# A change to a kernel

A Trainium2 kernel in raw Bass. Each change is traced through the code before it is run; then its result is given, and at the end why.

## The inputs

From the reference program:

~~~python
D_MODEL = 1024
BATCH = 1
SEQ = 128
DEPTH = 2
DEC_BATCH = 1
DEC_SEQ = 256
PAST_LEN = 128
GRID_W = 64
N_MIXERS = 2
N_RWKV_LAYERS = (DEPTH + 1) // 2
N_NA_LAYERS = DEPTH // 2
HEAD_DIM = 64
N_HEADS = D_MODEL // HEAD_DIM
DECAY_LORA = 64
ICLR_LORA = 64
GATE_LORA = 128
WIN_ROWS = 8
WIN_COLS = 16
N_GROUPS = 4
EXPERTS_PER_GROUP = 4
N_EXPERTS = N_GROUPS * EXPERTS_PER_GROUP
TOP_K_IN_GROUP = 2
D_EXPERT = 256
N_MOD = 6
NORM_EPS = 1e-6
GN_EPS = 64e-5
ATTN_BLOCK = 128
kernel_name = 'bidir_rwkv7_natten_hmoe_step'
~~~

The reference program's inputs, by name, type and shape:

~~~text
x_prompt: float32 [1, 128, 1024]
x_sample: float32 [1, 256, 1024]
c: float32 [1, 1024]
state_rwkv: float32 [1, 1, 2, 16, 64, 64]
cache_na_k: float32 [1, 1, 128, 16, 64]
cache_na_v: float32 [1, 1, 128, 16, 64]
c_ctx: float32 [1024]
norm_mix: float32 [2, 1024]
norm_ffn: float32 [2, 1024]
ada_w: float32 [2, 1024, 6144]
ada_b: float32 [2, 6144]
rwkv_mu: float32 [1, 6, 1024]
rwkv_w_r: float32 [1, 1024, 1024]
rwkv_w_k: float32 [1, 1024, 1024]
rwkv_w_v: float32 [1, 1024, 1024]
rwkv_w_o: float32 [1, 1024, 1024]
rwkv_w0: float32 [1, 2, 1024]
rwkv_w1: float32 [1, 2, 1024, 64]
rwkv_w2: float32 [1, 2, 64, 1024]
rwkv_a0: float32 [1, 2, 1024]
rwkv_a1: float32 [1, 2, 1024, 64]
rwkv_a2: float32 [1, 2, 64, 1024]
rwkv_g1: float32 [1, 1024, 128]
rwkv_g2: float32 [1, 128, 1024]
rwkv_k_k: float32 [1, 1024]
rwkv_k_a: float32 [1, 1024]
rwkv_r_k: float32 [1, 16, 64]
rwkv_lnx_g: float32 [1, 1024]
rwkv_lnx_b: float32 [1, 1024]
na_w_qkv: float32 [1, 1024, 3072]
na_w_o: float32 [1, 1024, 1024]
na_rpb: float32 [1, 16, 15, 31]
moe_w_grp: float32 [2, 1024, 4]
moe_b_grp: float32 [2, 4]
moe_w_exp: float32 [2, 1024, 16]
moe_b_exp: float32 [2, 16]
moe_w1: float32 [2, 16, 1024, 256]
moe_w3: float32 [2, 16, 1024, 256]
moe_w2: float32 [2, 16, 256, 1024]
final_norm: float32 [1024]
~~~

## The kernel

This version passes the check below. Parts that the changes do not touch are left out, as marked.

~~~python
from contextlib import ExitStack
import numpy as np
import concourse.bass as bass
from concourse import mybir
F32 = mybir.dt.float32
BF16 = mybir.dt.bfloat16
I32 = mybir.dt.int32
ALU = mybir.AluOpType
ACT = mybir.ActivationFunctionType
AX = mybir.AxisListType
P = 128
D = 1024
DC = D // P
CTX, LAT = 128, 256
T = CTX + LAT
NT = T // P
H, HD = 16, 64
NS = 6
PIECE = 2048
NE, DE = 16, 256
# ... lines 21 to 31 left out
EPS, GN_EPS = 1e-6, 64e-5
GRID, ROWS = 64, LAT // 64
WIN_C = 16
BIG = 1e30
V_NMIX, V_NFFN, V_FIN, V_C, V_CCTX, V_MU, V_KK, V_KA, V_RK = 0, 16, 32, 40, 48, 56, 104, 112, 120
# ... lines 37 to 39 left out
S_Y, S_PF, S_PB, S_AF, S_AB, S_R, S_K, S_V, S_NKK = range(9)
# ... lines 41 to 43 left out
    same = (s[:, None] // HD) == (s[None, :] // HD)
# ... lines 45 to 86 left out
class Kernel:
    def __init__(self, nc, a, ctx):
# ... lines 89 to 93 left out
        sb = self.sb
        self.slab = sb("slab", [P, NSLAB, SLAB])
        self.ring = sb("ring", [P, NS, PIECE])
        self.ws = sb("ws", [P, 2 * 4864])
        self.ident = sb("ident", [P, P])
        self.mean = sb("mean", [P, P])
        self.vec = sb("vec", [P, NV])
# ... lines 101 to 106 stand in the diff
        self.ep0 = sb("ep0", [P, 2, DC, NT])
        self.epe = sb("epe", [P, 2, DC, NT])
        self.headsum = sb("headsum", [P, DC, H])
        self.causal = sb("causal", [P, 2, 2, P], BF16)
        self.level = sb("level", [P, 2, len(LEVELS), HD], BF16)
        self.lower = sb("lower", [P, 256])
        self.ones16 = self.slab[:, S_NKK, 0:88].bitcast(BF16)
        spare = self.slab[:, S_K:S_NKK + 1, DC * T:SLAB].bitcast(I32)
# ... lines 115 to 117 left out
        self.psum = ctx.enter_context(nc.psum_tensor("psum", [P, 8, 512], F32))
        self.side = [self.slab[:, i, D:D + PIECE] for i in (S_PB, S_AF, S_K, S_V, S_NKK, S_PF)]
        self.side_in = nc.alloc_semaphore(name="side_in")
        self.ring_in = [nc.alloc_semaphore(name=f"ring_in{i}") for i in range(NS)]
        self.phase_sems = []
        self.ada_in = [nc.alloc_semaphore(name=f"ada_in{i}") for i in range(4)]
    def sb(self, name, shape, dt=F32):
        return self.ctx.enter_context(self.nc.sbuf_tensor(name, shape, dt))
    def sem(self, name):
        self.phase_sems.append(self.nc.alloc_semaphore(name=name))
        return self.phase_sems[-1]
    def block(self):
        def run(body):
            with self.nc.Block() as block:
                body(block)
            self.nc.clear_and_free_semaphores(self.phase_sems)
            self.nc.all_engine_barrier()
            self.phase_sems = []
        return run
    def act3(self, s):
        return self.slab[:, s, 0:DC * T].rearrange("p (c t) -> p c t", c=DC)
# ... lines 139 to 146 left out
    def whole(src, parts=DC):
# ... lines 148 to 184 left out
def load_piece(k, eng, n, first=0):
    if n >= len(k.plan) or k.plan[n] is None:
        return
    slot, before = n % NS, n - NS
    while before >= first and k.plan[before] is None and before not in k.used:
        before -= NS
    if before >= first and before in k.used:
        sem, value = k.used[before]
        eng.wait_ge(sem, value)
    for dst, src in k.plan[n](slot):
        eng.dma_start(dst, src).then_inc(k.ring_in[slot], 16)
def load_side(k, eng, layer, pieces):
    for i in pieces:
        name, e = (("moe_w1", "moe_w3", "moe_w2")[i // 2], PAIR[SIDE][i % 2])
        eng.dma_start(k.side[i], k.a[name][layer][e].rearrange("(p c) n -> p (c n)", p=P)).then_inc(k.side_in, 16)
def take_piece(k, eng, n):
    eng.wait_ge(k.ring_in[n % NS], k.arrival[n])
    return k.ring[:, n % NS, :]
def prefetch(k, eng, first, last):
    for n in range(first + NS, last + NS):
        load_piece(k, eng, n, first)
def piece_cols(w):
    return w.rearrange("p (c n) -> p c n", c=DC)
def load_tokens(k, eng, dst, sem):
    eng.dma_start(dst[:, 0, :], k.a["x_prompt"][0]).then_inc(sem, 16)
    eng.dma_start(dst[:, 1:NT, :], k.a["x_sample"][0].rearrange("(n p) d -> p n d", p=P)).then_inc(sem, 16)
def phase_inputs(k):
# ... lines 212 to 214 left out
    sig_c, masks_in = k.sem("sig_c"), k.sem("masks_in")
# ... lines 216 to 222 left out
    def _(block):
        @block.sync
        def _(sp):
            sp.dma_start(k.ident[:], a["c_ident"]).then_inc(consts_in, 16)
            rvecs = [("norm_mix", 0, 16), ("norm_ffn", 16, 16), ("final_norm", 32, 8), ("c", 40, 8), ("c_ctx", 48, 8),
                     ("rwkv_mu", 56, 48), ("rwkv_k_k", 104, 8), ("rwkv_k_a", 112, 8), ("rwkv_r_k", 120, 8)]
            for n, at, m in rvecs:
                sp.dma_start(rows[0][at:at + m, :], flat(a[n])).then_inc(vec_in, 16)
            for n, at, m in (("rwkv_w0", 0, 16), ("rwkv_a0", 16, 16), ("rwkv_lnx_g", 32, 8), ("rwkv_lnx_b", 40, 8)):
                sp.dma_start(rows[1][at:at + m, :], flat(a[n])).then_inc(vec_in, 16)
            sp.dma_start(rows[2], flat(a["ada_b"])).then_inc(vec_in, 16)
            for n in range(pieces):
                load_piece(k, sp, n)
        @block.scalar
        def _(act):
            load_tokens(k, act, xt, x_in)
            act.dma_start(k.mean[:], a["c_mean"]).then_inc(masks_in, 16)
# ... lines 240 to 245 left out
            c2 = k.vec[:, V_C:V_C + 16].rearrange("p (s c) -> p c s", s=2)
            nc.scalar.activation(k.silu_c[:, :, 0:1], c2[:, :, 1:2], ACT.Silu).then_inc(sig_c, 1)
            nc.scalar.activation(k.silu_c[:, :, 1:2], c2[:, :, 0:1], ACT.Silu).then_inc(sig_c, 1)
            act.wait_ge(x_t, 4)
            nc.scalar.copy(x3[:, 4:8, :], k.psum[:, 4:8, 0:T]).then_inc(x_half, 1)
# ... lines 251 to 256 stand in the diff
        @block.tensor
        def _(pe):
            pe.wait_ge(consts_in, 16)
            pe.wait_ge(vec_in, 16 * 14)
            at = 0
            for r in rows:
                n = r.shape[0]
                last = nc.tensor.transpose(vp[:, at:at + n], r, k.ident[0:n, 0:n])
                at += n
# ... lines 266 to 274 left out
        def _(dve):
            dve.wait_ge(vec_t, 1)
            nc.vector.tensor_copy(k.vec[:], vp).then_inc(vec_ok, 1)
            dve.wait_ge(vec_ok, 1)
            nc.vector.tensor_scalar(k.omka[:], k.vec[:, V_KA:V_KA + 8], -1.0, 1.0, ALU.mult, ALU.add).then_inc(x_half, 1)
            dve.wait_ge(x_t, 8)
            nc.vector.tensor_copy(x3[:, 0:4, :], k.psum[:, 0:4, 0:T]).then_inc(x_half, 1)
def flat(ap):
    names = "abcdef"[:len(ap.shape)]
    s = " ".join(names)
# ... lines 285 to 290 stand in the diff
    k.taken += DC
# ... lines 292 to 297 stand in the diff
        def _(pe):
            for c in range(DC):
                w = take_piece(k, pe, first + c)
                for g in range(4):
                    last = nc.tensor.matmul(k.psum[32 * g:32 * g + 32, 0, :], k.silu_c[:, c, :], w[:, 512 * g:512 * g + 512],
# ... lines 303 to 384 stand in the diff
    k.taken += 14
    mixed = k.sem("mixed")
    proj, read_out = k.sem("proj"), k.sem("proj_read")
    step = k.sem("shift_step")
    h, dx = k.act3(S_PF), k.act3(S_PB)
    mix = [k.act3(S_AF), k.act3(S_AB)]
    r3, k3, v3 = k.act3(S_R), k.act3(S_K), k.tok3(S_V)
    t1, t2 = k.ws[:, 0:T], k.ws[:, T:2 * T]
    zeros, zero_ok, zero_out = k.slab[:, S_NKK, 0:512], k.sem("zero_ok"), k.sem("zero_out")
# ... lines 394 to 397 left out
    def _(block):
        @block.vector
        def _(dve):
            n = 0
            for t0, t1_ in ((0, CTX), (CTX, T)):
                nc.vector.tensor_tensor(dx[:, :, t0 + 1:t1_ - 1], h[:, :, t0:t1_ - 2], h[:, :, t0 + 2:t1_], ALU.add).then_inc(step, 1)
                nc.vector.tensor_copy(dx[:, :, t0:t0 + 1], h[:, :, t0 + 1:t0 + 2]).then_inc(step, 1)
# ... lines 405 to 417 left out
        def _(pe):
# ... lines 419 to 443 left out
            for j in range(4):
                w = piece_cols(take_piece(k, pe, first + 10 + j))
# ... lines 446 to 452 left out
                    last.then_inc(proj, 1)
                    o += 1
# ... lines 455 to 460 stand in the diff
            nc.gpsimd.memset(zeros, 0.0).then_inc(zero_ok, 1)
        @block.scalar
        def _(act):
# ... lines 464 to 469 left out
            nc.scalar.activation(t1, bank(0)[:, 0:T], ACT.Tanh).then_inc(read_out, 1)
# ... lines 471 to 475 left out
            for dst in (r3, k3):
                for c in range(DC):
                    act.wait_ge(proj, o + 1)
                    nc.scalar.copy(dst[:, c, :], bank(o)[:, 0:T]).then_inc(read_out, 1)
# ... lines 480 to 486 left out
def phase_rwkv_rates(k):
    nc = k.nc
    first = k.taken
# ... lines 490 to 495 left out
    t1, t2 = k.ws[:, 0:T], k.ws[:, T:2 * T]
    reset = k.ws[:, 768:768 + NT * (P + 1)]
    cast = k.ws[0:H, 1160:1160 + D].rearrange("h (c p) -> h c p", c=DC)
    norm2, norm, inverse = (k.ws[0:H, 2200 + T * i:2200 + T * i + T] for i in range(3))
    mid = [k.ws[:, 3356 + 24 * d:3356 + 24 * d + 24] for d in range(2)]
    state = k.ws[0:HD, 3410:3410 + 2 * D]
    k3, kk, sq = k.act3(S_K), k.act3(S_NKK), k.act3(S_AF)
# ... lines 503 to 506 left out
    def _(block):
# ... lines 508 to 542 left out
        def _(sp):
            sp.dma_start(reset, k.a["c_reset"]).then_inc(consts2, 16)
            sp.dma_start(k.ws[0:H, 1160:1160 + D], k.a["c_headcast"]).then_inc(consts2, 16)
            sp.dma_start(state.rearrange("i (e h j) -> i e h j", e=2, h=H),
                         k.a["state_rwkv"][0, 0].rearrange("e h i j -> i e h j")).then_inc(state_in, 16)
            for i in range(4):
                load_ada(k, sp, i)
            prefetch(k, sp, first, first + 1)
        @block.scalar
        def _(act):
# ... lines 553 to 564 left out
            for d in range(2):
                dst = k.act3((S_AF, S_AB)[d])
                for c in range(DC):
                    act.wait_ge(z_done, 16 + 8 * d + c + 1)
                    nc.scalar.activation(dst[:, c, :], z_bank(d, c), ACT.Sigmoid,
                                         bias=k.vec[:, V_A0 + 8 * d + c:V_A0 + 8 * d + c + 1]).then_inc(z_read, 1)
# ... lines 571 to 609 left out
ADA = [(0, j) for j in range(4, 12)] + [(1, j) for j in range(12)]
ADA_SLOTS = (5, 0, 1, 2)
def load_ada(k, eng, i):
    n, half = divmod(i, 2)
    layer, j = ADA[n]
    src = k.a["ada_w"][layer].rearrange("(c p) n -> p c n", p=P)[:, 4 * half:4 * half + 4, 512 * j:512 * j + 512]
    eng.dma_start(k.ring[:, ADA_SLOTS[i % 4], :].rearrange("p (c n) -> p c n", c=4), src).then_inc(k.ada_in[i % 4], 16)
def phase_scan(k):
# ... lines 618 to 634 left out
    def at(step, q, per, local):
# ... lines 636 to 639 left out
        step, q = (step, q + 1) if q < 3 else (step + 1, 0)
# ... lines 641 to 644 left out
    class Dir:
        def __init__(self, d):
# ... lines 647 to 691 left out
    def _(block):
# ... lines 693 to 878 left out
        def _(act):
            def exps(d, q, n, odd, which):
# ... lines 881 to 884 left out
                for i in which:
                    dst, sign = ((ar[:, :, 0, :], -1), (ar[:, :, 1, :], -1), (kb[:, 0, :, :], 1))[i]
# ... lines 887 to 905 left out
            def mod_copy(r):
                for n, o in blocks(r):
                    layer, j = ADA[n]
# ... lines 909 to 950 left out
        def _(dve):
# ... lines 952 to 977 left out
            def masked(r, d, i):
# ... lines 979 to 981 left out
                dst = (b.ab, b.ak)[i].rearrange("p e c g t -> p (e c) g t")
# ... lines 983 to 1053 left out
            bias = k.vec[:, V_ADAB + 16:V_ADAB + 96].unsqueeze(2).to_broadcast([P, 80, 2])
# ... lines 1055 to 1117 left out
        def _(sp):
# ... lines 1119 to 1151 left out
            for step, q in ROUNDS:
# ... lines 1153 to 1160 left out
                if step == 0:
                    for d, b in enumerate(D2):
                        sp.wait_ge(s_copied[d], q + 1)
                        dst = new[d][4 * q:4 * q + 4].rearrange("(c e) i j -> e i c j", e=2)
                        for e in range(2):
                            sp.dma_start(dst[e], b.s_ctx[64 * e:64 * e + 64]).then_inc(s_out[d], 16)
# ... lines 1167 to 1171 left out
def residual(k, dve, x, c, acc, gate_at, sem):
    for s, (t0, t1) in enumerate(((0, CTX), (CTX, T))):
        k.nc.vector.scalar_tensor_tensor(x[:, c, t0:t1], acc[:, t0:t1], k.mod[:, gate_at + c, s:s + 1], x[:, c, t0:t1],
                                         ALU.mult, ALU.add).then_inc(sem, 1)
def phase_rwkv_out(k):
    nc = k.nc
    first = k.taken
    k.taken += 13
    names = ("block_in", "cast_in", "x_in2", "rates_sum", "bonus_a", "bonus_b", "bonus_t", "mean_done", "less_mean", "y_squared",
             "var_done", "var_eps", "var_root", "rstd_ok", "bonus_done", "bonus_read", "vt_done", "bonus_ok", "rs_done", "y_scaled",
             "y_affine", "y_bonus", "g_done", "y_gated", "x_turned", "x_read", "o_done", "o_read", "omka2_ok")
    (block_in, cast_in, x_in, rates_sum, bonus_a, bonus_b, bonus_t, mean_done, less_mean, y_squared, var_done, var_eps, var_root,
     rstd_ok, bonus_done, bonus_read, vt_done, bonus_ok, rs_done, y_scaled, y_affine, y_bonus, g_done, y_gated, x_turned, x_read,
     o_done, o_read, omka2_ok) = (k.sem("post_" + n) for n in names)
    ones = k.ws[:, 0:P]
    cast = k.ws[0:H, 1160:1160 + D].rearrange("h (c p) -> h c p", c=DC)
# ... lines 1188 to 1193 stand in the diff
        @block.tensor
        def _(pe):
            pe.wait_ge(block_in, 16)
# ... lines 1197 to 1216 left out
            for c in range(DC):
                if c >= 2:
                    pe.wait_ge(x_read, c - 1)
# ... lines 1220 to 1227 left out
            for c in range(DC):
# ... lines 1229 to 1232 left out
                nc.tensor.matmul(k.psum[:, c % 2, 0:T], cast[:, c, :], rstd, start=True, stop=True).then_inc(rs_done, 1)
                if c >= 2:
                    pe.wait_ge(y_gated, c - 1)
                nc.tensor.matmul(k.psum[:, (7, 2)[c % 2], 0:T], g2[:, P * c:P * c + P], k.sgate[:], start=True, stop=True).then_inc(g_done, 1)
            k.used[first] = (g_done, 8)
            for o in range(DC):
                if o % 2 == 0:
                    w = piece_cols(take_piece(k, pe, first + 1 + o // 2))
                if o < 2:
                    pe.wait_ge(bonus_ok, 8)
                else:
                    pe.wait_ge(o_read, 2 * (o - 1))
                for c in range(DC):
                    pe.wait_ge(y_gated, c + 1)
                    last = nc.tensor.matmul(k.psum[:, 5 + o % 2, 0:T], w[:, c, P * (o % 2):P * (o % 2) + P], y[:, c, :],
# ... lines 1248 to 1264 stand in the diff
                act.wait_ge(less_mean, c + 1)
                nc.scalar.activation(sq[:, c, :], y[:, c, :], ACT.Square).then_inc(y_squared, 1)
                act.wait_ge(bonus_done, c + 1)
# ... lines 1268 to 1270 left out
            nc.scalar.activation(root, var, ACT.Sqrt).then_inc(var_root, 1)
            for c in range(DC):
                act.wait_ge(x_turned, c + 1)
                nc.scalar.copy(x[:, c, :], k.psum[:, 3 + c % 2, 0:T]).then_inc(x_read, 1)
            for c in range(DC):
# ... lines 1276 to 1281 stand in the diff
            dve.wait_ge(omka2_ok, 1)
            for c in range(DC):
                dve.wait_ge(mean_done, c + 1)
                nc.vector.scalar_tensor_tensor(y[:, c, :], k.psum[:, c % 2, 0:T], -1.0 / HD, y[:, c, :], ALU.mult, ALU.add).then_inc(less_mean, 1)
                dve.wait_ge(rates_sum, c // 2 + 1)
                nc.vector.tensor_scalar(tb[:, c, :], tb[:, c, :], k.vec[:, V_KA + c:V_KA + c + 1], omka2[:, c:c + 1],
# ... lines 1288 to 1291 left out
                nc.vector.scalar_tensor_tensor(tb[:, c, :], r3[:, c, :], k.vec[:, V_RK + c:V_RK + c + 1], tb[:, c, :],
# ... lines 1293 to 1300 left out
            nc.vector.reciprocal(rstd, root).then_inc(rstd_ok, 1)
            for c in range(DC + 1):
# ... lines 1303 to 1305 left out
                if c:
                    b = c - 1
                    dve.wait_ge(y_affine, b + 1)
                    nc.vector.tensor_tensor(y[:, b, :], y[:, b, :], af[:, b, :], ALU.add).then_inc(y_bonus, 1)
                    dve.wait_ge(g_done, b + 1)
# ... lines 1311 to 1319 stand in the diff
    for n, lo, hi in (("grp", 0, 4), ("exp", 4, 20)):
        eng.dma_start(w[:, :, lo:hi], a["moe_w_" + n][layer].rearrange("(c p) n -> p c n", p=P)).then_inc(sem, 16)
        eng.dma_start(bias[:, lo:hi], a["moe_b_" + n][layer].partition_broadcast(P)).then_inc(sem, 16)
    eng.dma_start(k.ws[:, 180:192], a["c_order"]).then_inc(sem, 16)
    eng.dma_start(k.ws[:, 1024:1024 + P + 2 * NT + THRESHOLDS + 2 * PAIRS], a["c_count"]).then_inc(sem, 16)
def phase_router(k, layer, h_slab):
# ... lines 1326 to 1328 left out
    logit_done, step, exps, rows_turned, rows_read, rows_out, chosen, ranked, placed, listed = (
        k.sem(f"router{layer}_{n}") for n in names)
    h, rows = k.act3(h_slab), k.tok3(S_R)
    w = k.ws[:, 0:DC * 20].rearrange("p (c n) -> p c n", c=DC)
    bias, order = k.ws[:, 160:180], k.ws[:, 180:192].rearrange("p (n j) -> p n j", n=NT)
# ... lines 1334 to 1337 left out
    at = [192]
# ... lines 1339 to 1349 left out
    at[0] = 1200
    pick = buf(2, NT, NE)
    rank, high, blk, pos, part = (buf(NT, NE) for _ in range(5))
    over, over_sum, over_at, flags = buf(NE), buf(NE), buf(NE), buf(OVER, NE)
# ... lines 1354 to 1362 left out
    def _(block):
        @block.sync
        def _(sp):
            load_side(k, sp, layer, range(5, 6))
            for n in range(NT):
                sp.wait_ge(rows_read, 2 * n + 2)
                sp.dma_start(a["h_rows"][P * n:P * n + P, :], rows[:, n, :]).then_inc(rows_out, 16)
            sp.wait_ge(rows_out, 16 * NT)
# ... lines 1371 to 1399 left out
        def _(act):
            for i in range(2 * NT):
                act.wait_ge(rows_turned, i + 1)
                nc.scalar.copy(rows[:, i // 2, :].rearrange("t (c p) -> t p c", c=DC)[:, 64 * (i % 2):64 * (i % 2) + 64, :],
                               k.psum[:, 3 + i % 4, :].rearrange("t (p c) -> t p c", c=DC)).then_inc(rows_read, 1)
            act.wait_ge(step, 3)
            nc.scalar.activation(gexp, rel, ACT.Exp).then_inc(exps, 1)
            act.wait_ge(step, SECOND)
            nc.scalar.activation(e2, m2, ACT.Exp).then_inc(exps, 1)
        @block.gpsimd
        def _(pool):
            nc.gpsimd.memset(ones, 1.0).then_inc(chosen, 1)
        @block.vector
        def _(dve):
# ... lines 1414 to 1446 left out
            total = k.psum[:, 7, 3 * NE:4 * NE]
# ... lines 1448 to 1494 left out
def phase_moe(k, layer):
    nc, a = k.nc, k.a
    first = k.taken
# ... lines 1498 to 1533 left out
    def _(block):
        @block.tensor
        def _(pe):
# ... lines 1537 to 1559 left out
            def flip(s):
# ... lines 1561 to 1564 left out
                for f in range(2):
                    at = 256 * (s % 2) + P * f
# ... lines 1567 to 1591 left out
        def _(sp):
            prefetch(k, sp, first, first + len(ringed))
# ... lines 1594 to 1653 left out
        def _(dve):
            for s in range(PAIRS):
# ... lines 1656 to 1665 left out
                nc.vector.tensor_copy(turned_hid[s % 2].rearrange("q (f s) -> q f s", f=2)[:, :, 0:n],
                                      k.psum[:, 4, 256 * (s % 2):256 * (s % 2) + 256].rearrange("q (f s) -> q f s", f=2)[:, :, 0:n]).then_inc(flip_ok, 1)
                dve.wait_ge(y_done, 2 * s + 2)
# ... lines 1669 to 1680 stand in the diff
        @block.sync
        def _(sp):
            for n in range(NT):
                for i in range(2):
                    sp.dma_start(got[i][:, n, :], a["y_rows"][T * i + P * n:T * i + P * n + P, :]).then_inc(fetched[n], 16)
        @block.tensor
        def _(pe):
            for n in range(NT):
                pe.wait_ge(summed, n + 1)
                for c in range(DC):
# ... lines 1691 to 1696 stand in the diff
                dve.wait_ge(fetched[n], 32)
                nc.vector.tensor_scalar(got[0][:, n, :], got[0][:, n, :], weight[:, 0, n:n + 1], None, ALU.mult).then_inc(weighed, 1)
                dve.wait_ge(weighed, n + 1)
                nc.vector.scalar_tensor_tensor(got[1][:, n, :], got[1][:, n, :], weight[:, 1, n:n + 1], got[0][:, n, :],
                                               ALU.mult, ALU.add).then_inc(summed, 1)
# ... lines 1702 to 1707 stand in the diff
    k.taken += 12
    proj, read_out, kt_done, kt_ok, stored = (k.sem("qkv_" + n) for n in ("done", "read", "kt_done", "kt_ok", "stored"))
    padded, rpb_in, pad_out, cap_in, bias_in, capped = (
# ... lines 1711 to 1713 left out
    h, q3, k3, v3 = k.act3(S_Y), k.act3(S_PF), k.act3(S_PB), k.tok3(S_V)
# ... lines 1715 to 1719 left out
    bias = slabs[:, 0:H * 6 * GRID].rearrange("p (h e n) -> p h e n", h=H, e=6)
# ... lines 1721 to 1725 left out
    def _(block):
# ... lines 1727 to 1753 left out
        def _(sp):
            sp.dma_start(k_tok, a["cache_na_k"][0, 0].rearrange("t h d -> t (h d)")).then_inc(ctx_in, 16)
            sp.dma_start(v_tok, a["cache_na_v"][0, 0].rearrange("t h d -> t (h d)")).then_inc(ctx_in, 16)
            prefetch(k, sp, first, first + 12)
            sp.wait_ge(kt_ok, 1)
            sp.dma_start(a["new_k"][0, 0].rearrange("t h d -> t (h d)"), new_k).then_inc(stored, 16)
            sp.wait_ge(read_out, 28)
            sp.dma_start(a["new_v"][0, 0].rearrange("t h d -> t (h d)"), v3[:, 0, :]).then_inc(stored, 16)
            sp.wait_ge(stored, 32)
        @block.scalar
        def _(act):
# ... lines 1765 to 1770 left out
            for half in range(2):
                for e in range(6):
                    row = e + 5 - half
                    src = bass.AP(tensor=a["scratch"].tensor, offset=row * P, ap=[[1, GRID], [15 * P, H], [1, GRID]])
                    act.dma_start(bias[64 * half:64 * half + 64, :, e, :], src).then_inc(bias_in, 16)
            for o in range(28):
                act.wait_ge(proj, o + 1)
                if o < 8:
                    nc.scalar.mul(q3[:, o, CTX:T].rearrange("p (r n) -> p r n", n=GRID),
                                  bank(o)[:, CTX:T].rearrange("p (r n) -> p r n", n=GRID)[:, :, ::-1], HD ** -0.5).then_inc(q_lat, 1)
                    nc.scalar.mul(q3[:, o, 0:CTX], bank(o)[:, 0:CTX], HD ** -0.5).then_inc(read_out, 1)
# ... lines 1782 to 1787 left out
        def _(dve):
            nc.vector.memset(k.ws[0:H, 1024:1024 + 15 * P], 0.0).then_inc(padded, 1)
            dve.wait_ge(kt_done, 1)
            nc.vector.tensor_copy(new_k.rearrange("p (b n) -> p b n", b=2), k.psum[:, 6:8, :]).then_inc(kt_ok, 1)
            dve.wait_ge(bias_in, 192)
            dve.wait_ge(cap_in, 16)
            for g in range(4):
                part = bias[:, 4 * g:4 * g + 4].rearrange("p h e n -> p (h e) n")
                nc.vector.tensor_tensor(part, part, cap.unsqueeze(1).to_broadcast([P, 24, GRID]), ALU.min).then_inc(capped, 1)
            dve.wait_ge(kc_done, 1)
            nc.vector.tensor_copy(kc.rearrange("p c t -> p (c t)").rearrange("p (b n) -> p b n", b=2), k.psum[:, 6:8, :]).then_inc(kc_ok, 1)
def phase_attention(k):
# ... lines 1800 to 1804 left out
    bias = slabs[:, 0:H * 6 * GRID].rearrange("p (h n) -> p h n", h=H)
    v_ctx = k.slab[:, S_NKK, D:2 * D]
    kc = k.slab[:, S_NKK, 2 * D:3 * D].rearrange("p (c t) -> p c t", c=DC)
    LK = LAT + CTX
    UNITS = [(0, 0), (1, 0), (0, 1), (1, 1)]
    CTX_TOP, SELF_TOP = (0, 2, 4, 5), (1, 3)
    EXPS = 2 * len(UNITS) + 2
    def probs(c, e, t):
        at = 1792 * (c % 3) + LK * (2 * e + t)
        return k.ws[:, at:at + LK]
    def probs_ctx(c, e):
        at = 1792 * (c % 3) + 4 * LK + CTX * e
        return k.ws[:, at:at + CTX]
    PT, LAG = 3 * 1792, 2
    def turned(c, e, j):
        at = PT + 1792 * (c % 2) + (1024 * e + 256 * j)
        return k.ws[:, at:at + 256]
    def turned_ctx(c, e):
        at = PT + 1792 * (c % 2) + 768 + 128 * e
# ... lines 1824 to 1830 left out
    def _(block):
# ... lines 1832 to 1892 left out
        def _(pool):
            for c in range(DC):
                pool.wait_ge(sum_ok, 2 * c + 2)
                inverse = stats(c, 26, 6)
                for e in range(2):
                    for t in range(2):
                        p = probs(c, e, t)
                        nc.gpsimd.tensor_scalar(p, p, inverse[:, 2 * t + e:2 * t + e + 1], None, ALU.mult).then_inc(p_ok, 1)
                    if e == 0:
                        for h in range(2):
                            p = probs_ctx(c, h)
                            nc.gpsimd.tensor_scalar(p, p, inverse[:, 4 + h:5 + h], None, ALU.mult).then_inc(p_ok, 1)
        @block.scalar
        def _(act):
            def exps(c, u):
# ... lines 1908 to 1916 left out
                if t == 0:
                    nc.scalar.activation(probs_ctx(c, e), score_bank(e, 0)[:, LK:LK + CTX], ACT.Exp,
                                         bias=stats(c, SELF_TOP[e], 1), accum_out=stats(c, 24 + e, 1)).then_inc(e_ok, 1)
            def turn_out(c, e):
# ... lines 1921 to 1923 left out
                if e == 0:
                    at = PT + 1792 * (c % 2) + 512
                    nc.scalar.copy(k.ws[:, at:at + 512], k.psum[:, 5, :]).then_inc(pt_act, 1)
# ... lines 1927 to 1935 left out
        def _(dve):
            def ctx_maxima(c, t):
                dve.wait_ge(s_done, 2 * c + t + 1)
                if t == 0:
                    src, dst = k.psum[:, 0:2, LAT:LAT + 2 * CTX].rearrange("p e (g n) -> p e g n", g=2), stats(c, 0, 4)
                    dst = dst.rearrange("p (e g) -> p e g", e=2)
                else:
                    src, dst = k.psum[:, 2:4, LAT:LK], stats(c, 4, 2)
                nc.vector.tensor_reduce(dst, src, AX.X, ALU.max, negate=True).then_inc(ctx_max, 1)
# ... lines 1945 to 1952 left out
            def turn_out(c, e):
# ... lines 1954 to 1956 left out
                at = PT + 1792 * (c % 2) + 1024 * e
                nc.vector.tensor_copy(k.ws[:, at:at + 512], k.psum[:, 4, :]).then_inc(pt_dve, 1)
            def sums(c):
# ... lines 1960 to 1962 left out
                nc.vector.reciprocal(stats(c, 26, 6), stats(c, 20, 6)).then_inc(sum_ok, 1)
            def put(c):
# ... lines 1965 to 1968 left out
                nc.vector.tensor_copy(ot[:, c, 0:CTX], o[:, LAT:LK]).then_inc(o_ok, 1)
            for c in range(DC + LAG):
# ... lines 1971 to 1977 left out
                if c < DC:
                    sums(c)
                if c >= LAG:
                    put(c - LAG)
def phase_na_out(k):
    nc = k.nc
    first = k.taken
# ... lines 1985 to 1990 stand in the diff
        def _(pe):
            for m in range(DC):
                if m % 2 == 0:
                    w = piece_cols(take_piece(k, pe, first + m // 2))
                if m >= 4:
                    pe.wait_ge(added, 2 * (m - 3))
                for c in range(DC):
                    last = nc.tensor.matmul(k.psum[:, 4 + m % 4, 0:T], w[:, c, P * (m % 2):P * (m % 2) + P], ot[:, c, :],
# ... lines 1999 to 2012 stand in the diff
    y, out = k.act3(y_slab), k.tok3(out_slab)
    @k.block()
    def _(block):
        @block.tensor
        def _(pe):
            for n in range(NT):
                for g in range(2):
                    for c in range(4):
                        last = nc.tensor.transpose(k.psum[:, 2 * n + g, P * c:P * c + P], y[:, 4 * g + c, P * n:P * n + P], k.ident[:])
                    last.then_inc(turned, 1)
        @block.vector
        def _(dve):
            for n in range(NT):
                for g in range(2):
                    dve.wait_ge(turned, 2 * n + g + 1)
                    nc.vector.tensor_copy(out[:, n, 512 * g:512 * g + 512], k.psum[:, 2 * n + g, :]).then_inc(read_out, 1)
        @block.sync
        def _(sp):
            for n in range(NT):
                sp.wait_ge(read_out, 2 * n + 2)
                dst = k.a["y_prompt"][0] if n == 0 else k.a["y_sample"][0, P * (n - 1):P * n, :]
                sp.dma_start(dst, out[:, n, :]).then_inc(stored, 16)
            sp.wait_ge(stored, 48)
# ... lines 2036 to 2040 left out
OUTPUTS = [("y_prompt", (1, CTX, D)), ("y_sample", (1, LAT, D)), ("new_state", (1, 1, 2, H, HD, HD)),
           ("new_k", (1, 1, CTX, H, HD)), ("new_v", (1, 1, CTX, H, HD))]
def program(nc, a, ctx):
    k = Kernel(nc, a, ctx)
    add_pieces(k)
# ... lines 2046 to 2069 stand in the diff
        s()
    return k
def kernel(**inputs):
# ... lines 2073 to 2091 left out
~~~

## The check

Each version is built for the chip and then run in the instruction-level simulator with its race detector on. The run must end, and the outputs must be finite and agree with the reference within bounds. A version can fail by a data race, a semaphore race, a deadlock, NaN or inf, wrong values, a read of memory that it has not written, or a refusal by the build. The simulator fills memory that was never written with NaN and refuses most reads of bytes that still belong to an earlier tile. The race detector takes semaphore waits and drains, with what follows from them, as order. Queue order serves between TensorE's matmuls and transposes, except in the row-tile case below; on another engine it does not order a compute instruction's write after an earlier compute instruction's read, whatever the distance. It also counts as data races, when nothing orders them, two engines on one PSUM bank and 32-partition quadrant, reads included; two matmuls from different row tiles of one tiling mode into one bank and quadrant; and two Pool instructions in which different Q7 cores both read or both write the same 16 partitions, the cores being counted from each operand's start partition. A wait on an engine's compute instruction covers its earlier compute instructions. Most reads of SBUF or PSUM bytes last written under another tensor's name are refused, padding included.

## Change 1, to the kernel above

~~~diff
--- before.py
+++ after.py
@@ -101,6 +101,7 @@
         self.mod = sb("mod", [P, 96, 2])
         self.silu_c = sb("silu_c", [P, DC, 32])
         self.sel = sb("sel", [P, 2])
+        self.eps = sb("eps", [P, 1])
         self.omka = sb("omka", [P, DC])
         self.sgate = sb("sgate", [P, T])
         self.s0t = sb("s0t", [P, 2, DC, HD])
@@ -251,6 +252,7 @@
         @block.gpsimd
         def _(pool):
             nc.gpsimd.memset(k.silu_c[:, :, 2:32], 0.0).then_inc(sig_c, 1)
+            nc.gpsimd.memset(k.eps[:], EPS).then_inc(sig_c, 1)
             pool.wait_ge(masks_in, 96)
             nc.gpsimd.tensor_copy(k.causal[:].rearrange("p d k t -> p (d k t)"), masks[:, 0:4 * P]).then_inc(sig_c, 1)
             nc.gpsimd.tensor_copy(k.level[:].rearrange("p d l t -> p (d l t)"), masks[:, 4 * P:]).then_inc(sig_c, 1)
@@ -285,6 +287,85 @@
     if len(ap.shape) > 1:
         ap = ap.rearrange(f"{s} -> ({s})")
     return ap.rearrange("(r q) -> r q", q=P)
+class Norm:
+    ACT_PART, POOL_PART, DVE_PART = (0, 1, 3, 4, 6), (2, 5), (7,)
+    SQ = 5000
+    def __init__(self, k, name, x_slab, h_slab, tmp_slab, v_gain, mod_at, banks):
+        self.k, self.mod_at = k, mod_at
+        names = ("squared", "added", "summed", "rooted", "inverted", "spread", "scaled", "gained", "moved")
+        (self.squared, self.added, self.summed, self.rooted, self.inverted, self.spread, self.scaled, self.gained, self.moved) = (
+            k.sem(f"{name}_{n}") for n in names)
+        self.x, self.h, self.tmp = k.act3(x_slab), k.act3(h_slab), k.act3(tmp_slab)
+        self.gain = k.vec[:, v_gain:v_gain + DC]
+        self.ms, self.rstd = k.psum[:, banks[0], 0:NT], k.psum[:, banks[1], 0:T]
+        at = self.SQ
+        self.total, self.sq = k.ws[:, at:at + T], [k.ws[:, at + T * (i + 1):at + T * (i + 2)] for i in range(2)]
+        at += 3 * T
+        self.root, self.inverse = k.ws[:, at:at + NT], k.ws[:, at + 4:at + 4 + NT]
+        self.warm = k.ws[:, at + 8:at + 9]
+        self.gs = k.ws[:, at + 16:at + 32].rearrange("p (c s) -> p c s", s=2)
+    def square(self, act, c):
+        dst = self.total if c == 0 else self.sq[c % 2]
+        if c >= 3:
+            act.wait_ge(self.added, c - 2)
+        self.k.nc.scalar.activation(dst, self.x[:, c, :], ACT.Square).then_inc(self.squared, 1)
+    def add(self, dve, c):
+        dve.wait_ge(self.squared, c + 1)
+        if c > 1:
+            dve.wait_ge(self.added, c - 1)
+        self.k.nc.vector.tensor_tensor(self.total, self.total, self.sq[c % 2], ALU.add).then_inc(self.added, 1)
+    def mean_of_total(self, pe):
+        pe.wait_ge(self.added, DC - 1)
+        for n in range(NT):
+            last = self.k.nc.tensor.matmul(self.ms[:, n:n + 1], self.total[:, P * n:P * n + P], self.k.mean[:, 0:1],
+                                           start=True, stop=True)
+        last.then_inc(self.summed, 1)
+    def mean_of(self, c, squares):
+        for n in range(NT):
+            last = self.k.nc.tensor.matmul(self.ms[:, n:n + 1], squares[:, P * n:P * n + P], self.k.mean[:, 0:1],
+                                           start=c == 0 and n == 0, stop=c == DC - 1 and n == NT - 1)
+        last.then_inc(self.summed, 1)
+    def warm_root(self):
+        self.k.nc.scalar.activation(self.warm, self.k.eps[:], ACT.Sqrt).then_inc(self.moved, 1)
+    def take_root(self, act, sums):
+        act.wait_ge(self.summed, sums)
+        self.k.nc.scalar.activation(self.root, self.ms, ACT.Sqrt, bias=self.k.eps[:]).then_inc(self.rooted, 1)
+    def invert(self, dve):
+        dve.wait_ge(self.rooted, 1)
+        self.k.nc.vector.reciprocal(self.inverse, self.root).then_inc(self.inverted, 1)
+    def broadcast(self, pe):
+        pe.wait_ge(self.inverted, 1)
+        for n in range(NT):
+            last = self.k.nc.tensor.matmul(self.rstd[:, P * n:P * n + P], self.inverse[:, n:n + 1].to_broadcast([P, P]), self.k.ident[:],
+                                           start=True, stop=True)
+        last.then_inc(self.spread, 1)
+    def scale(self, dve):
+        dve.wait_ge(self.spread, 1)
+        for c in range(DC):
+            self.k.nc.vector.tensor_tensor(self.tmp[:, c, :], self.x[:, c, :], self.rstd, ALU.mult).then_inc(self.scaled, 1)
+    def gains(self):
+        at = self.mod_at + DC
+        self.k.nc.vector.scalar_tensor_tensor(self.gs, self.k.mod[:, at:at + DC, :], 1.0,
+                                              self.gain.unsqueeze(2).to_broadcast([P, DC, 2]), ALU.add, ALU.mult).then_inc(self.gained, 1)
+    def shift_act(self, act):
+        act.wait_ge(self.gained, 1)
+        for c in self.ACT_PART:
+            act.wait_ge(self.scaled, c + 1)
+            for s, (t0, t1) in enumerate(((0, CTX), (CTX, T))):
+                self.k.nc.scalar.activation(self.h[:, c, t0:t1], self.tmp[:, c, t0:t1], ACT.Identity,
+                                            bias=self.k.mod[:, self.mod_at + c, s:s + 1], scale=self.gs[:, c, s:s + 1]).then_inc(self.moved, 1)
+    def shift_on(self, eng, ops, part):
+        eng.wait_ge(self.gained, 1)
+        for c in part:
+            eng.wait_ge(self.scaled, c + 1)
+            for s, (t0, t1) in enumerate(((0, CTX), (CTX, T))):
+                ops.tensor_scalar(self.h[:, c, t0:t1], self.tmp[:, c, t0:t1], self.gs[:, c, s:s + 1],
+                                  self.k.mod[:, self.mod_at + c, s:s + 1], ALU.mult, ALU.add).then_inc(self.moved, 1)
+    def scale_final(self, dve):
+        dve.wait_ge(self.spread, 1)
+        for c in range(DC):
+            self.k.nc.vector.scalar_tensor_tensor(self.h[:, c, :], self.x[:, c, :], self.gain[:, c:c + 1], self.rstd,
+                                                  ALU.mult, ALU.mult).then_inc(self.scaled, 1)
 def phase_ada(k):
     nc = k.nc
     first = k.taken
@@ -292,6 +373,8 @@
     multiplied, copied, turned, added = (k.sem(f"ada_{n}") for n in ("multiplied", "copied", "turned", "added"))
     rows = k.ws[:, 0:512]
     acc = k.psum[:, 1, :].rearrange("p (t g x) -> p g t x", t=4, g=4)[:, :, :, 0:2]
+    norm = Norm(k, "mix0", S_Y, S_PF, S_NKK, V_NMIX, 0, (2, 3))
+    squares = k.act3(S_AF)
     @k.block()
     def _(block):
         @block.tensor
@@ -303,82 +386,42 @@
                                             start=c == 0, stop=c == DC - 1)
                 last.then_inc(multiplied, 1)
                 k.used[first + c] = (multiplied, c + 1)
+                if c == 2:
+                    for o in range(DC):
+                        pe.wait_ge(norm.squared, o // 2 + 1)
+                        norm.mean_of(o, squares[:, o, :])
+                if c == 4:
+                    norm.broadcast(pe)
             pe.wait_ge(copied, 1)
             for t in range(4):
                 last = nc.tensor.transpose(k.psum[:, 1, P * t:P * t + P], rows[:, P * t:P * t + P], k.ident[:])
             last.then_inc(turned, 1)
         @block.sync
         def _(sp):
-            prefetch(k, sp, first, first + DC)
+            prefetch(k, sp, first, first + DC - 2)
         @block.scalar
         def _(act):
+            norm.warm_root()
+            for g in range(4):
+                nc.scalar.activation(squares[:, 2 * g:2 * g + 2, :], norm.x[:, 2 * g:2 * g + 2, :], ACT.Square).then_inc(norm.squared, 1)
+            norm.take_root(act, DC)
             act.wait_ge(multiplied, DC)
             nc.scalar.copy(rows, k.psum[:, 0, :]).then_inc(copied, 1)
+            norm.shift_act(act)
+        @block.gpsimd
+        def _(pool):
+            norm.shift_on(pool, nc.gpsimd, Norm.POOL_PART)
         @block.vector
         def _(dve):
+            norm.invert(dve)
+            norm.scale(dve)
             dve.wait_ge(turned, 1)
             bias = k.vec[:, V_ADAB:V_ADAB + 16].rearrange("p (g t) -> p g t", g=4)
             nc.vector.tensor_tensor(k.mod[:, 0:16, :].rearrange("p (g t) s -> p g t s", g=4), acc,
                                     bias.unsqueeze(3).to_broadcast([P, 4, 4, 2]), ALU.add).then_inc(added, 1)
-def phase_norm(k, name, x_slab, h_slab, tmp_slab, v_gain, mod_at, router=None):
-    nc = k.nc
-    squared, summed, meaned, rooted, scaled = (k.sem(f"{name}_{s}") for s in ("squared", "summed", "meaned", "rooted", "scaled"))
-    step, out_act = k.sem(f"{name}_step"), k.sem(f"{name}_act")
-    x, h, tmp = k.act3(x_slab), k.act3(h_slab), k.act3(tmp_slab)
-    acc = k.psum[:, 0, 0:T]
-    ms, root, rstd = (k.ws[:, 4096 + T * i:4096 + T * i + T] for i in range(3))
-    gs = k.ws[:, 4096 + 3 * T:4096 + 3 * T + 16].rearrange("p (c s) -> p c s", s=2)
-    router_in = k.sem(f"{name}_router_in")
-    gain = k.vec[:, v_gain:v_gain + DC]
-    @k.block()
-    def _(block):
-        @block.sync
-        def _(sp):
-            if router is not None:
-                load_router(k, router, sp, router_in)
-                load_side(k, sp, router, range(5))
-                sp.wait_ge(router_in, 96)
-        @block.scalar
-        def _(act):
-            for g in range(4):
-                nc.scalar.activation(tmp[:, 2 * g:2 * g + 2, :], x[:, 2 * g:2 * g + 2, :], ACT.Square).then_inc(squared, 1)
-            act.wait_ge(meaned, 1)
-            nc.scalar.activation(root, ms, ACT.Sqrt).then_inc(rooted, 1)
-            if mod_at is not None:
-                for c in range(4, DC):
-                    act.wait_ge(scaled, c - 3)
-                    for s, (t0, t1) in enumerate(((0, CTX), (CTX, T))):
-                        nc.scalar.activation(h[:, c, t0:t1], tmp[:, c, t0:t1], ACT.Identity,
-                                             bias=k.mod[:, mod_at + c, s:s + 1], scale=gs[:, c, s:s + 1]).then_inc(out_act, 1)
-        @block.tensor
-        def _(pe):
-            for c in range(DC):
-                pe.wait_ge(squared, c // 2 + 1)
-                last = nc.tensor.matmul(acc, k.mean[:], tmp[:, c, :], start=c == 0, stop=c == DC - 1)
-            last.then_inc(summed, 1)
-        @block.vector
-        def _(dve):
-            if mod_at is not None:
-                nc.vector.scalar_tensor_tensor(gs, k.mod[:, mod_at + DC:mod_at + 2 * DC, :], 1.0,
-                                               gain.unsqueeze(2).to_broadcast([P, DC, 2]), ALU.add, ALU.mult).then_inc(step, 1)
-            else:
-                nc.vector.tensor_copy(gs[:, :, 0], gain).then_inc(step, 1)
-            dve.wait_ge(summed, 1)
-            nc.vector.tensor_scalar(ms, acc, EPS, None, ALU.add).then_inc(meaned, 1)
-            dve.wait_ge(rooted, 1)
-            nc.vector.reciprocal(rstd, root).then_inc(step, 1)
-            dve.wait_ge(step, 2)
-            for c in list(range(4, DC)) + list(range(4)):
-                nc.vector.tensor_tensor(tmp[:, c, :], x[:, c, :], rstd, ALU.mult).then_inc(scaled, 1)
-            for c in range(4):
-                dve.wait_ge(scaled, c + 5)
-                if mod_at is None:
-                    nc.vector.tensor_scalar(h[:, c, :], tmp[:, c, :], gs[:, c, 0:1], None, ALU.mult).then_inc(step, 1)
-                    nc.vector.tensor_scalar(h[:, c + 4, :], tmp[:, c + 4, :], gs[:, c + 4, 0:1], None, ALU.mult).then_inc(step, 1)
-                else:
-                    for s, (t0, t1) in enumerate(((0, CTX), (CTX, T))):
-                        nc.vector.tensor_scalar(h[:, c, t0:t1], tmp[:, c, t0:t1], gs[:, c, s:s + 1],
-                                                k.mod[:, mod_at + c, s:s + 1], ALU.mult, ALU.add).then_inc(step, 1)
+            dve.wait_ge(added, 1)
+            norm.gains()
+            norm.shift_on(dve, nc.vector, Norm.DVE_PART)
 def phase_rwkv_project(k):
     nc = k.nc
     first = k.taken
@@ -455,6 +498,8 @@
                 k.used[first + 10 + j] = (proj, o)
         @block.sync
         def _(sp):
+            for n in range(first + NS - 2, first + NS):
+                load_piece(k, sp, n, n)
             prefetch(k, sp, first, first + 14)
         @block.gpsimd
         def _(pool):
@@ -1188,6 +1233,7 @@
     var, root, rstd = (k.ws[0:H, 2200 + T * i:2200 + T * i + T] for i in range(3))
     omka2 = k.ws[:, 130:138]
     y, sq, tb = k.act3(S_Y), k.act3(S_PF), k.act3(S_PB)
+    norm, router_in = Norm(k, "ffn0", S_AB, S_Y, S_PF, V_NFFN, 24, (3, 4)), k.sem("ffn0_router_in")
     af, ab, r3, k3, v3, xt, x = (k.act3(S_AF), k.act3(S_AB), k.act3(S_R), k.act3(S_K), k.tok3(S_V), k.tok3(S_NKK), k.act3(S_AB))
     @k.block()
     def _(block):
@@ -1248,17 +1294,28 @@
                                             start=c == 0, stop=c == DC - 1)
                 last.then_inc(o_done, 1)
                 k.used[first + 1 + o // 2] = (o_done, o + 1)
+            pe.wait_ge(x_read, 8)
+            norm.mean_of_total(pe)
+            norm.broadcast(pe)
         @block.sync
         def _(sp):
             sp.dma_start(ones, k.a["c_block"]).then_inc(block_in, 16)
             sp.dma_start(k.ws[0:H, 1160:1160 + D], k.a["c_headcast"]).then_inc(cast_in, 16)
             load_tokens(k, sp, xt, x_in)
             prefetch(k, sp, first - NS + 4, first)
-            prefetch(k, sp, first, first + 13)
+            for n in (first + 17, first + 18):
+                load_piece(k, sp, n, n)
+            sp.wait_ge(y_gated, 8)
+            load_router(k, 0, sp, router_in)
+            load_side(k, sp, 0, range(5))
+            for n in range(first + 13, first + 17):
+                load_piece(k, sp, n, first)
+            sp.wait_ge(router_in, 96)
         @block.gpsimd
         def _(pool):
             for g in range(4):
                 nc.gpsimd.tensor_tensor(tb[:, 2 * g:2 * g + 2, :], af[:, 2 * g:2 * g + 2, :], ab[:, 2 * g:2 * g + 2, :], ALU.add).then_inc(rates_sum, 1)
+            norm.shift_on(pool, nc.gpsimd, Norm.POOL_PART)
         @block.scalar
         def _(act):
             for c in range(DC):
@@ -1276,6 +1333,12 @@
                 act.wait_ge(y_scaled, c + 1)
                 nc.scalar.activation(y[:, c, :], y[:, c, :], ACT.Identity, bias=k.vec[:, V_LB + c:V_LB + c + 1],
                                      scale=k.vec[:, V_LG + c:V_LG + c + 1]).then_inc(y_affine, 1)
+            norm.warm_root()
+            for o in range(DC):
+                act.wait_ge(o_read, 2 * o + 2)
+                norm.square(act, o)
+            norm.take_root(act, 1)
+            norm.shift_act(act)
         @block.vector
         def _(dve):
             nc.vector.tensor_scalar(omka2, k.omka[:], 2.0, None, ALU.mult).then_inc(omka2_ok, 1)
@@ -1311,9 +1374,16 @@
                     dve.wait_ge(y_bonus, b + 1)
                     nc.vector.tensor_tensor(y[:, b, :], y[:, b, :], k.psum[:, (7, 2)[b % 2], 0:T], ALU.mult).then_inc(y_gated, 1)
             dve.wait_ge(x_read, 8)
+            norm.gains()
             for o in range(DC):
                 dve.wait_ge(o_done, o + 1)
                 residual(k, dve, x, o, k.psum[:, 5 + o % 2, 0:T], 16, o_read)
+                if o >= 2:
+                    norm.add(dve, o - 1)
+            norm.add(dve, DC - 1)
+            norm.invert(dve)
+            norm.scale(dve)
+            norm.shift_on(dve, nc.vector, Norm.DVE_PART)
 def load_router(k, layer, eng, sem):
     a = k.a
     w, bias = k.ws[:, 0:DC * 20].rearrange("p (c n) -> p c n", c=DC), k.ws[:, 160:180]
@@ -1669,12 +1739,13 @@
                 if s >= 2:
                     dve.wait_ge(y_out[s % 2], 16 * (s // 2))
                 nc.vector.tensor_copy(ys[s % 2][0:n, 512:D], k.psum[0:n, 6, :]).then_inc(y_half1, 1)
-def phase_moe_out(k, layer, x_slab):
+def phase_moe_out(k, layer, x_slab, name, v_gain, mod_at):
     nc, a = k.nc, k.a
     fetched = [k.sem(f"moe{layer}_fetched{n}") for n in range(NT)]
     weighed, summed, y_turned, x_added = (k.sem(f"moe{layer}_{n}") for n in ("weighed", "summed", "y_turned", "x_added"))
     got = [k.tok3(S_R), k.tok3(S_PF)]
     x = k.act3(x_slab)
+    norm = Norm(k, name, x_slab, S_Y, S_PF, v_gain, mod_at, (0, 1))
     weight = k.ws[:, WEIGHT_AT:WEIGHT_AT + 2 * NT].rearrange("p (k n) -> p k n", k=2)
     @k.block()
     def _(block):
@@ -1691,6 +1762,26 @@
                     last = nc.tensor.transpose(k.psum[:, c, P * n:P * n + P], got[1][:, n, P * c:P * c + P], k.ident[:])
                     if n == NT - 1:
                         last.then_inc(y_turned, 1)
+            pe.wait_ge(x_added, 4)
+            for c in range(DC):
+                pe.wait_ge(norm.squared, c + 1)
+                norm.mean_of(c, norm.total if c == 0 else norm.sq[c % 2])
+            norm.broadcast(pe)
+        @block.scalar
+        def _(act):
+            norm.warm_root()
+            for c in range(DC):
+                act.wait_ge(x_added, 2 * c + 2)
+                if c >= 3:
+                    act.wait_ge(norm.summed, c - 1)
+                nc.scalar.activation(norm.total if c == 0 else norm.sq[c % 2], x[:, c, :], ACT.Square).then_inc(norm.squared, 1)
+            norm.take_root(act, DC)
+            if mod_at is not None:
+                norm.shift_act(act)
+        @block.gpsimd
+        def _(pool):
+            if mod_at is not None:
+                norm.shift_on(pool, nc.gpsimd, Norm.POOL_PART)
         @block.vector
         def _(dve):
             for n in range(NT):
@@ -1702,6 +1793,14 @@
             for c in range(DC):
                 dve.wait_ge(y_turned, c + 1)
                 residual(k, dve, x, c, k.psum[:, c, 0:T], 48 * layer + 40, x_added)
+            if mod_at is not None:
+                norm.gains()
+                norm.invert(dve)
+                norm.scale(dve)
+                norm.shift_on(dve, nc.vector, Norm.DVE_PART)
+            else:
+                norm.invert(dve)
+                norm.scale_final(dve)
 def phase_qkv(k):
     nc, a = k.nc, k.a
     first = k.taken
@@ -1985,6 +2084,7 @@
     k.taken += 6
     done, added = (k.sem("na_out_" + n) for n in ("done", "added"))
     ot, x = k.act3(S_Y), k.act3(S_AB)
+    norm, router_in = Norm(k, "ffn1", S_AB, S_Y, S_PF, V_NFFN + 8, 72, (0, 1)), k.sem("ffn1_router_in")
     @k.block()
     def _(block):
         @block.tensor
@@ -1999,14 +2099,40 @@
                                             start=c == 0, stop=c == DC - 1)
                 last.then_inc(done, 1)
                 k.used[first + m // 2] = (done, m + 1)
+            norm.mean_of_total(pe)
+            norm.broadcast(pe)
         @block.sync
         def _(sp):
-            prefetch(k, sp, first, first + 6)
+            load_router(k, 1, sp, router_in)
+            load_side(k, sp, 1, range(5))
+            for n in (first + 10, first + 11):
+                load_piece(k, sp, n, n)
+            for n in range(first + 6, first + 10):
+                load_piece(k, sp, n, first)
+            sp.wait_ge(router_in, 96)
+        @block.scalar
+        def _(act):
+            norm.warm_root()
+            for m in range(DC):
+                act.wait_ge(added, 2 * m + 2)
+                norm.square(act, m)
+            norm.take_root(act, 1)
+            norm.shift_act(act)
+        @block.gpsimd
+        def _(pool):
+            norm.shift_on(pool, nc.gpsimd, Norm.POOL_PART)
         @block.vector
         def _(dve):
+            norm.gains()
             for m in range(DC):
                 dve.wait_ge(done, m + 1)
                 residual(k, dve, x, m, k.psum[:, 4 + m % 4, 0:T], 64, added)
+                if m >= 2:
+                    norm.add(dve, m - 1)
+            norm.add(dve, DC - 1)
+            norm.invert(dve)
+            norm.scale(dve)
+            norm.shift_on(dve, nc.vector, Norm.DVE_PART)
 def phase_store(k, y_slab, out_slab):
     nc = k.nc
     turned, read_out, stored = (k.sem("store_" + n) for n in ("turned", "read", "stored"))
@@ -2046,24 +2172,19 @@
     steps = [
         lambda: phase_inputs(k),
         lambda: phase_ada(k),
-        lambda: phase_norm(k, "mix0", S_Y, S_PF, S_NKK, V_NMIX, 0),
         lambda: phase_rwkv_project(k),
         lambda: phase_rwkv_rates(k),
         lambda: phase_scan(k),
         lambda: phase_rwkv_out(k),
-        lambda: phase_norm(k, "ffn0", S_AB, S_Y, S_PF, V_NFFN, 24, router=0),
         lambda: phase_router(k, 0, S_Y),
         lambda: phase_moe(k, 0),
-        lambda: phase_moe_out(k, 0, S_AB),
-        lambda: phase_norm(k, "mix1", S_AB, S_Y, S_PF, V_NMIX + 8, 48),
+        lambda: phase_moe_out(k, 0, S_AB, "mix1", V_NMIX + 8, 48),
         lambda: phase_qkv(k),
         lambda: phase_attention(k),
         lambda: phase_na_out(k),
-        lambda: phase_norm(k, "ffn1", S_AB, S_Y, S_PF, V_NFFN + 8, 72, router=1),
         lambda: phase_router(k, 1, S_Y),
         lambda: phase_moe(k, 1),
-        lambda: phase_moe_out(k, 1, S_AB),
-        lambda: phase_norm(k, "final", S_AB, S_Y, S_PF, V_FIN, None),
+        lambda: phase_moe_out(k, 1, S_AB, "final", V_FIN, None),
         lambda: phase_store(k, S_Y, S_PF),
     ]
     for s in steps:
~~~

### Trace

1. Hunks, in order.
 - Constructor and `phase_inputs`: new `k.eps` [P, 1], filled by Pool with a memset.
 - `Norm`: nine semaphores; ws columns 5000 to 6183; two PSUM banks; row means by matmul, then root, inverse, broadcast, scale, shift.
 - `phase_ada`: mix0 norm inside, banks 2 and 3, squares in S_AF; prefetch shortened by two pieces.
 - `phase_norm` removed.
 - `phase_rwkv_project`: loads first+4 and first+5 itself.
 - `phase_rwkv_out`: ffn0 norm on banks 3 and 4; the sync queue is rewritten around ring pieces first+13 to first+18, the router tables and side weights.
 - `phase_moe_out`: norm on banks 0 and 1.
 - `phase_na_out`: norm on banks 0 and 1; ring pieces first+6 to first+11.
 - `program`: steps dropped.

2. `eps` is written in the first phase and read by `warm_root` in later blocks. `all_engine_barrier` separates them. No printed line waits on `sig_c`, whose count grows.

3. Norm layout: total 5000:5384, sq 5384:6152, root 6152:6155, inverse 6156:6159, warm 6160, gs 6168:6184. No overlap among them, and ws has 9728 columns. In `phase_rwkv_out` the other printed ws uses end at 2200+3*384=3352. WEIGHT_AT is left out.

4. Accumulation in `mean_of`: `start=c == 0 and n == 0`, three columns of one bank. The first matmul clears the bank's bits; columns 1 and 2 then find clear bits and overwrite; for c=1..7 all three add. The Trainium skill's PSUM page gives this as a working idiom: first_mm only on the first matmul issued in the bank, with disjoint columns. `mean_of_total` and `broadcast` use start=True each time, but nothing there accumulates across matmuls, and a clear leaves data alone. For the broadcast, out[i, j] = inverse[j, n], as wanted.

5. Ada order: squared reaches 4; PE at c=2 waits for 1,1,2,2,..,4; summed reaches 8; ACT root, DVE inverse, PE broadcast at c=4. ACT waits `multiplied` only after the root, so there is no cycle. `gains` follows `wait_ge(added, 1)`, and `shift_act` waits `gained`, which covers `mod` too. Banks 0 and 1 are apart from 2 and 3.

6. Ada ring: `prefetch(first, first + DC - 2)` loads first+6 to first+11. Project starts at first+8, so its own +4 and +5 are first+12 and first+13. Their slots held ada pieces 6 and 7, finished before the barrier. `load_piece(k, sp, n, n)` makes `before = n - 6 < first`, hence no wait, which is safe here. Per-slot order is kept.

7. `square`/`add` chain: square 0 goes to total, square 1 to sq[1], square 2 to sq[0]; square 3 waits added 1, which read sq[1]. Add 7 waits added 6. `mean_of_total` waits 7. In rwkv_out, residual o is followed by add(o-1), needing squared o, which needs o_read 2o: already issued. No deadlock. In moe_out, c=3 waits summed 2, covering the read of sq[1] by mean 1; banks 0 and 1 are freed by x_added 4.

8. rwkv_out, rewritten sync queue. Pieces used by this phase: `k.used[first] = (g_done, 8)` and `k.used[first + 1 + o // 2]`, so first to first+4. With NS=6 the slot is n % 6, so:
 - first+13 to first+16 share slots with first+1 to first+4;
 - first+17 shares with first+5, free as far as the printed uses show;
 - first+18 shares with first+12, first+6 and first.
 Is first+18 held back until piece first is done?

9. The new code issues `for n in (first+17, first+18): load_piece(k, sp, n, n)` before `sp.wait_ge(y_gated, 8)`. In `load_piece`, before = first+12, and the bound is first = n = first+18. Both `before >= first` tests are false, so no wait is emitted. The removed `prefetch(k, sp, first, first + 13)` passed the phase's own first: with +12 and +6 empty in the plan, the walk went first+12, first+6, first and found `k.used[first]`, giving a wait on g_done 8. That wait has gone with it.

10. Could first+18 be empty, or piece first be something other than a ring reader? `k.taken += 13` puts first+13 at the first MoE piece, and first+18 is the sixth, inside the expert weights. Piece first is marked used at g_done 8, right after the matmuls reading `g2[:, P * c:P * c + P]`. The definition of g2 and the plan are left out, but that mark says g2's bytes stay needed until eight gate matmuls are done. Sync's earlier commands carry no wait that reaches g_done: const loads, tokens, and a prefetch of first+4 and first+5. So the MoE weights are sent to g2's slot near the start of the phase, while PE reads it much later, after the means, variance and transposes.

11. Same pattern in na_out: pieces first to first+3 are used (`first + m // 2`) and six are taken. First+10 and first+11 fall on slots of first+4 and first+5, unused; first+6 to +9 go through `load_piece(k, sp, n, first)` and wait on `done`. Correct there, which shows the offset error is special to the phase with five pieces.

12. The other loads of rwkv_out: router tables overwrite ws 0:192 (ones, omka2) and 1024 on (cast), side weights overwrite parts of S_PB, S_AF, S_K, S_V and S_NKK. y_gated 8 implies g_done 8, the rs matmuls, the y_bonus reads of af, and the earlier transposes on the in-order PE. Those close.

13. Weighing: the ring write of first+18 against the gate matmuls' reads of g2 has no order. Wrong gates would follow, and ring_in of that slot also gets an early extra 16 beside PE's arrival wait, but the unordered write against reads is the direct fault and exists on every schedule. Forecast: a data race in `phase_rwkv_out`, with the left-out g2 and plan lines as the remaining doubt.

Verdict before the run: it fails with a data race (chance of passing: 14 in 100).

### Result

The version failed with a data race.

~~~text
RaceCondition: Single-core race (core 0)
WRITE(ring) without proper synchronization with prior op WRITE(ring) that updates ring_in5 to 64, but this WRITE only waited on ring_in5 >= 48. Both are SDMA packets (numbered per (queue, engine) ring, over the whole run, in the order their producers registered them): prior is packets on HWDGE queue of SP (qSPDynamicHW) engines 0,1,2,3,4,5,6,7,8,9,10,11,12,13,14,15 (#269 on engine 0); current is packets on HWDGE queue of SP (qSPDynamicHW) engines 0,1,2,3,4,5,6,7,8,9,10,11,12,13,14,15 (#279 on engine 0): same ring (engine 0), but no packet from #269 up to (not including) #279 carries DMB or WB, [cut]
Prior Instruction I-6595 :  SP DMACopy wait:S[scan_ada_mul]>=40 out=[dt.float32@ring_set+10240:[[12288, 128], [1, 1024]]] in=[dt.float32@rwkv_g2_set:[[1024, 128], [1, 1024]]] queue=qSPDynamicHW mode=Copy oob_is_err=True cce_op=AluOpType.bypass single_packet=False ant_dge_precooked=True  update:S[ring_in5]+=16
Current Instruction I-6939 :  SP DMACopy out=[dt.float32@ring_set+10240:[[12288, 128], [1, 2048]]] in=[dt.float32@moe_w2_set+262144:[[2048, 128], [1, 2048]]] queue=qSPDynamicHW mode=Copy oob_is_err=True cce_op=AluOpType.bypass single_packet=False ant_dge_precooked=True  update:S[ring_in5]+=16
~~~

## Trying a fix

Step 9 found this fault: its missing g_done 8 wait is why the current `moe_w2_set` write (piece first+18, slot 5) is unordered after the prior `rwkv_g2_set` write, which takes `ring_in5` to 64. Passing `first` restores the walk to `k.used[first]`.

~~~diff
--- before.py
+++ after.py
@@ -1305,5 +1305,5 @@
             prefetch(k, sp, first - NS + 4, first)
             for n in (first + 17, first + 18):
-                load_piece(k, sp, n, n)
+                load_piece(k, sp, n, first)
             sp.wait_ge(y_gated, 8)
             load_router(k, 0, sp, router_in)
~~~

For first+18 the walk goes first+12, first+6, first and emits a wait on g_done 8, after the last read of g2 and, through PE's likely arrival wait, after its load. First+17 finds no used piece and stays early. No gate matmul needs a later sync command, so no cycle arises, and each piece is still loaded once. The remaining risk is a fault the early stop hid, in the rewritten router and side loads or the later norms. Chance of passing: 77 in 100.

The patched version passed the check.

The patch cures the fault: the passing run confirms that the look-back for first+18 reaches a sufficient wait. It gives up the early load of first+18, but no other part of the change. That first+17 "finds no used piece" assumes that no left-out line marks first+5 or first+11 in `k.used`, and the run does not show it. The printed calls with bound n in `phase_rwkv_project` and `phase_na_out` need no mending. The patched version was not run on a chip.

## Why change 1 failed

The deciding rule: on one ring a later DMA's write is not ordered after an earlier DMA's write. The message applies it, and the Trainium skill's DMA page asks for a completion wait. Before the change, `prefetch(k, sp, first, first + 13)` supplied it through `g_done`. On a chip (not run) the gates could be wrong: expert weights can replace g2 before its matmuls.

The trace in hindsight. Step 9 decided it, and step 8 gave the slot sharing. Step 13 put the reads of g2 first, while the message names the two DMA writes; the missing wait is the same, and step 13 also noted the early 16 on the slot's `ring_in`.

Steps 9 and 10 rested on left-out plan and g2 lines. The message settles that g2 and `moe_w2` share a slot, and the patched version's pass supports the walk to first. PE's taking of g2 is not printed, but the pass bears out that its arrival is ordered before `g_done` 8.

Step 8's doubt about first+17 is nearly closed: the failing run issued that load first and reported nothing on it, and the patched version passed, though with the bound first. The closures in steps 4, 7, 11 and 12 stand beside a passing version with the same lines.

To carry over. When a ring load is moved out of a shared prefetch loop and given a new lower bound, run the look-back by hand for each piece: find the slot's last real occupant and check that the bound still lets the walk reach its recorded wait, or that something else, such as the barrier between two phases, already orders the load after that occupant.
